# A change to a kernel

A Trainium2 kernel in raw Bass. Each change is traced through the code before it is run; then its result is given, and at the end why.

## The inputs

From the reference program:

~~~python
D_MODEL = 1024
BATCH = 1
SEQ = 2048
DEPTH = 2
DEC_BATCH = 8
DEC_SEQ = 1
PAST_LEN = 2048
PAGE_SIZE = 128
N_A = DEPTH // 2
N_B = DEPTH - N_A
N_HEADS = 16
HEAD_DIM = 64
N_KV = 2
GROUP = N_HEADS // N_KV
D_MAIN = N_HEADS * HEAD_DIM
D_RNN = D_MAIN
N_BLOCKS = 16
BLOCK_W = D_RNN // N_BLOCKS
CONV_W = 4
LRU_C = 8.0
WINDOW = 128
ROPE_THETA = 10000.0
N_MEM = 256
MEM_HEADS = 4
MEM_HD = 128
D_MEMW = MEM_HEADS * MEM_HD
D_IN = 2 * D_MAIN + 2 * D_MEMW
D_CAT = D_MAIN + D_MEMW
EPS = 1e-6
NEG = -1e30
kernel_name = "hawk_yoco_swa_sink_memxattn_step"
_drawn_inputs = setup_inputs
def setup_inputs(seed: int = 0) -> dict:
    key = jax.random.key(seed)
    ks = jax.random.split(key, 25)
    nrm = jax.random.normal
    a0 = jax.random.uniform(ks[20], (N_A, D_RNN), minval=0.9, maxval=0.999)
    return {
        'x_prompt': nrm(ks[0], (BATCH, SEQ, D_MODEL), jnp.float32),
        'x_sample': nrm(ks[1], (DEC_BATCH, DEC_SEQ, D_MODEL), jnp.float32),
        'cache_mem_k': nrm(ks[2], (DEPTH, DEC_BATCH, N_MEM, MEM_HEADS, MEM_HD), jnp.float32),
        'cache_mem_v': nrm(ks[3], (DEPTH, DEC_BATCH, N_MEM, MEM_HEADS, MEM_HD), jnp.float32),
        'state_lru_h': 0.5 * nrm(ks[4], (N_A, DEC_BATCH, D_RNN), jnp.float32),
        'state_conv': nrm(ks[5], (N_A, DEC_BATCH, CONV_W - 1, D_RNN), jnp.float32),
        'cache_win_k': nrm(ks[6], (DEC_BATCH, WINDOW, N_KV, HEAD_DIM), jnp.float32),
        'cache_win_v': nrm(ks[7], (DEC_BATCH, WINDOW, N_KV, HEAD_DIM), jnp.float32),
        'mem_prompt': nrm(ks[8], (BATCH, N_MEM, D_MODEL), jnp.float32),
        'norm_g': 1.0 + 0.05 * nrm(ks[9], (DEPTH, D_MODEL), jnp.float32),
        'w_in': nrm(ks[10], (DEPTH, D_MODEL, D_IN), jnp.float32) * D_MODEL ** -0.5,
        'w_out': nrm(ks[11], (DEPTH, D_CAT, D_MODEL), jnp.float32) * D_CAT ** -0.5,
        'mem_norm_g': 1.0 + 0.05 * nrm(ks[12], (DEPTH, D_MODEL), jnp.float32),
        'w_mem_kv': nrm(ks[13], (DEPTH, D_MODEL, 2 * D_MEMW), jnp.float32) * D_MODEL ** -0.5,
        'conv_w': nrm(ks[14], (N_A, CONV_W, D_RNN), jnp.float32) * CONV_W ** -0.5,
        'conv_b': 0.02 * nrm(ks[15], (N_A, D_RNN), jnp.float32),
        'lru_wa': nrm(ks[16], (N_A, N_BLOCKS, BLOCK_W, BLOCK_W), jnp.float32) * BLOCK_W ** -0.5,
        'lru_ba': 0.1 * nrm(ks[17], (N_A, D_RNN), jnp.float32),
        'lru_wx': nrm(ks[18], (N_A, N_BLOCKS, BLOCK_W, BLOCK_W), jnp.float32) * BLOCK_W ** -0.5,
        'lru_bx': 0.1 * nrm(ks[19], (N_A, D_RNN), jnp.float32),
        'lru_lambda': jnp.log(a0) - jnp.log1p(-a0),
        'kv_norm_g': 1.0 + 0.05 * nrm(ks[21], (D_MODEL,), jnp.float32),
        'w_kv': nrm(ks[22], (D_MODEL, 2 * N_KV * HEAD_DIM), jnp.float32) * D_MODEL ** -0.5,
        'sinks': 0.5 * nrm(ks[23], (N_B, N_HEADS), jnp.float32),
        'final_g': 1.0 + 0.05 * nrm(ks[24], (D_MODEL,), jnp.float32),
    }
def setup_inputs(seed=0):
    import zlib
    import numpy as np
    out = dict(_drawn_inputs(seed))
    spreads = {}
    factors = {}
    for name, (base, spread) in spreads.items():
        noise = np.random.default_rng([zlib.crc32(name.encode()), seed]).standard_normal(out[name].shape)
        drawn = base * np.exp(spread * noise) if base else spread * noise
        out[name] = __import__('jax').numpy.asarray(drawn.astype(out[name].dtype))
    for name, factor in factors.items():
        out[name] = (out[name] * factor).astype(out[name].dtype)
    return out
~~~

## The kernel

This version passes the check below. Parts that the changes do not touch are left out, as marked.

~~~python
import numpy as np
import concourse.bass as bass
from concourse import mybir
from contextlib import ExitStack
F32 = mybir.dt.float32
F32R = mybir.dt.float32r
ALU = mybir.AluOpType
ACT = mybir.ActivationFunctionType
AX_X = mybir.AxisListType.X
D = 1024
KT = D // 128
T = 2048
TT = T // 128
NS = 8
TA = T + NS
CH = 512
NCH = T // CH
DIN = 3072
DMEM = 512
CAT = 1536
NI = CAT // 128
NMH = 4
# ... lines 23 to 30 left out
R_CW, R_CB, R_BA, R_BX, R_LAM, R_G, R_KVG, R_MG, R_ST, R_H0, NR = 0, 4, 5, 6, 7, 8, 10, 11, 13, 37, 45
PAIRS = [(i + 16) % 32 for i in range(32)]
PAIRED = [16 * q + 32 * h + i for q in range(2) for h in range(2) for i in range(16)]
class Chain:
    def __init__(self, eng, sem, base=0):
        self.eng, self.sem, self.base, self.n = eng, sem, base, 0
    def link(self, ins):
        ins.then_inc(self.sem, 1)
        self.n += 1
        self.eng.wait_ge(self.sem, self.base + self.n)
class Mem:
    def __init__(self, nc, ctx):
# ... lines 43 to 49 left out
        self.V0 = self.WK + 10048
        self.end = 229344
        def fixed(name, shape, dt=F32):
            place[0] += self.size(shape)
            return self.at(name, shape, place[0] - self.size(shape), dt)
        place = [self.WK]
        self.ident = fixed("ident", [128, 128])
        self.prm = fixed("prm", [128, KT, NR])
        self.dvp = fixed("dvp", [128, KT, 4])
        self.pick = fixed("pick", [128, 128])
        self.tmask = fixed("tmask", [128, 2, 128])
        self.sink_bc = fixed("sink_bc", [128, NH])
        self.sink_col = fixed("sink_col", [128, 1])
# ... lines 63 to 78 stand in the diff
        self.HI3, self.LO3 = self.HI + 3 * q, self.LO + 3 * q
        self.hn = [self.at(f"hn{c}", [128, KT, CH], p) for c, p in enumerate((self.V0, self.V0 + q, self.HI3, self.LO3))]
        s = KT * 256 * 4
        self.w_raw = [self.at(f"w_raw{p}", [128, KT, 256], self.WS + 2 * s * p) for p in range(2)]
        self.w_lo = [self.at(f"w_lo{p}", [128, KT, 256], self.WS + 2 * s * p, F32R) for p in range(2)]
        self.w_hi = [self.at(f"w_hi{p}", [128, KT, 256], self.WS + 2 * s * p + s, F32R) for p in range(2)]
# ... lines 85 to 91 left out
        self.wo_lo = self.at("wo_lo", [128, NI, D], self.LO, F32R)
        self.psum = ctx.enter_context(nc.psum_tensor("bank", [128, 8, 512], F32))
# ... lines 94 to 100 stand in the diff
        return -(-int(np.prod(shape[1:])) * 4 // 32) * 32
    def at(self, name, shape, off, dt=F32):
        size = int(np.prod(shape[1:])) * 4
        assert off + size <= 229344, (name, off + size)
        return self.nc.alloc_sbuf_tensor_at(name, shape, dt, offset=off)
def bc(ap, n):
    return ap.unsqueeze(ap.ndim).broadcast_to(list(ap.shape) + [n])
def start(nc, m, sem, A, outs):
    ld, ids, pr_tr, prm, soft, exp_r = (sem("su_" + s) for s in ("ld", "ids", "tr", "prm", "soft", "exp"))
# ... lines 110 to 114 left out
    V0 = m.V0
    NMK = 8
    SLOT = (0, 1, 2, 3, 0, 1, 4, 1)
    w_raw, w_lo, w_hi = ([*own, *(m.at(f"mk_{n}{p}", [128, KT, 256], o + d, dt) for p, o in enumerate((m.HI + 2 * KT * CH * 4, m.LO + 2 * KT * CH * 4, m.HI3)))]
# ... lines 119 to 130 left out
    rows = m.at("rows", [NR, D], V0 + 45088)
# ... lines 132 to 142 left out
    def sync(s, first_item):
        def load_x(t):
            if t >= 3:
                s.wait_ge(x_y, t - 2)
            src = A["x_prompt"][0, t * 128:(t + 1) * 128, :] if t < TT else A["x_sample"].rearrange("b s d -> (b s) d")
# ... lines 148 to 163 left out
        for r, n, src in srcs:
            s.dma_start(rows[r:r + n, :], src).then_inc(ld, 16)
# ... lines 166 to 191 left out
    def pool(g):
        g.memset(m.ident[:, :], 0.0).then_inc(ids, 1)
        g.memset(m.pick[:, :], 0.0).then_inc(ids, 1)
        g.memset(m.eps, EPS).then_inc(ids, 1)
        g.memset(m.tmask[:, :, :], 0.0).then_inc(ids, 1)
        g.memset(m.neg, NEG).then_inc(ids, 1)
        g.wait_ge(ids, 5)
        g.affine_select(out=m.ident[:, :], in_=m.ident[:, :], compare_op=ALU.not_equal, fill=1.0,
                        base=0, pattern=[[-1, 128]], channel_multiplier=1).then_inc(ids, 1)
        g.affine_select(out=m.pick[:, :], in_=m.pick[:, :], compare_op=ALU.is_ge, fill=1.0,
                        base=0, pattern=[[-1, 128]], channel_multiplier=1).then_inc(ids, 1)
        g.affine_select(out=m.tmask[:, 0, :], in_=m.tmask[:, 0, :], compare_op=ALU.is_ge, fill=1.0,
# ... lines 204 to 209 stand in the diff
                            ALU.subtract).then_inc(mk_lo, 1)
    def scalar(act):
        def memory_hi(l):
            for k in range(KT):
                nc.scalar.activation(hh[l][:, k, :], raw[:, k, :], ACT.Copy, scale=m.prm[:, k, R_MG + l:R_MG + l + 1]).then_inc(mm_hh, 1)
        def weights_hi(i):
            act.wait_ge(mk_ld[SLOT[i]], 16 * nth_in(i))
            nc.scalar.activation(w_hi[SLOT[i]][:, :, :], w_raw[SLOT[i]][:, :, :], ACT.Copy).then_inc(mk_hi, 1)
# ... lines 218 to 230 left out
        def high(t):
            n = n_of(t)
            act.wait_ge(x_tr, t + 1)
            for h in range(2):
                src = m.bank[4 + 2 * (t % 2) + h].rearrange("p (k c) -> p k c", k=4)[:, :, 0:n]
                dst = (m.hi[t // 4][:, 4 * h:4 * h + 4, t % 4 * 128:(t % 4 + 1) * 128] if t < TT else m.xs[:, 4 * h:4 * h + 4, 0:NS])
                nc.scalar.activation(dst, src, ACT.Copy).then_inc(x_hi, 1)
        def natural(i):
# ... lines 239 to 241 left out
            nc.scalar.activation(nat[:, :, :], m.bank[2 + nth_k(i) % 2].rearrange("p (t c) -> p t c", t=2), ACT.Copy).then_inc(mk_na, 1)
# ... lines 243 to 246 left out
        act.wait_ge(ids, 5)
# ... lines 248 to 254 left out
        act.wait_ge(prm, 1)
# ... lines 256 to 275 left out
        nc.scalar.activation(sp[:, 1, :], sp[:, 0, :], ACT.Exp).then_inc(exp_r, 1)
    def vector(v, c):
# ... lines 278 to 284 stand in the diff
            nc.vector.tensor_scalar(xm[:, t, :], xm[:, t, :], st[:, 16 + t:17 + t], None, ALU.mult).then_inc(mm_x, 1)
        def memory_lo(l):
            for k in range(KT):
                v.wait_ge(mm_hh, l * KT + k + 1)
                nc.vector.scalar_tensor_tensor(hl[l][:, k, :], raw[:, k, :], m.prm[:, k, R_MG + l:R_MG + l + 1],
# ... lines 290 to 299 left out
        def low(t):
            n = n_of(t)
            for h in range(2):
                v.wait_ge(x_hi, 2 * t + h + 1)
                src = m.bank[4 + 2 * (t % 2) + h].rearrange("p (k c) -> p k c", k=4)[:, :, 0:n]
                e = slice(4 * h, 4 * h + 4)
# ... lines 306 to 311 stand in the diff
            v.wait_ge(mk_done, i + 1)
            if l == 1 and not is_k(i):
# ... lines 314 to 316 left out
            nc.vector.tensor_copy(dst, m.bank[i % 2].rearrange("p (t c) -> p t c", t=2)).then_inc(mk_ev, 1)
# ... lines 318 to 356 left out
    def tensor(pe):
        def flip(t):
# ... lines 359 to 420 left out
def items(nc, m, sem, l, A, st, prior=None):
    P = f"it{l}_"
# ... lines 423 to 426 left out
    B = {n: 0 for n in names}
    if l == 0:
        S = {n: sem(P + n) for n in names}
        loaded, row_stored = ([sem(f"{P}{n}{p}") for p in range(2)] for n in ("w_loaded", "row_stored"))
        stored = [sem(f"{P}stored{p}") for p in range(4)]
    else:
        S = {n: prior["S"][n] if n in prior["S"] else st[n] if n in st else sem(P + n) for n in names}
        loaded, row_stored, stored = prior["loaded"], prior["row_stored"], prior["stored"]
# ... lines 435 to 438 left out
    loaded_0 = row_stored_0 = 16 * (NI // 2) * l
    stored_0 = [8 * NCH * NI * l] * 2 + [0] * 2
    NG = 2 if l == 0 else 4
    after = lambda n, count: (S[n], B[n] + count)
# ... lines 443 to 445 left out
    V0 = m.V0
# ... lines 447 to 466 left out
    row = m.srow_st
    mx, negm, rs, rinv, es = (m.stat[:, 8 * i:8 * i + 8] for i in range(5))
    sden = m.stat[:, 40:48]
    row_bank = {"kv": S3, "mem": S3, "main": S3 if l == 0 else T1}
    NP = (NI - NMH) // 2
    NW = NI + l
    first = {"kv": 0, "mem": l, "main": l + NMH}
    G = NMH * NCH
    def item(kind, i, p):
        return 2 * i + p + first[kind]
# ... lines 477 to 480 left out
    def before(i, p, c, n=1):
# ... lines 482 to 485 left out
    def load_w(s, w):
        s.dma_start(m.w_raw[w % 2][:, :, :], A["w_items"][l][w]).then_inc(loaded[w % 2], 16)
# ... lines 488 to 492 left out
    gain = lambda w: R_KVG if l == 1 and w == 0 else R_G + l
    halves = (range(0, KT // 2), range(KT // 2, KT))
    def weights_act(act, w, ks=range(KT)):
        act.wait_ge(loaded[w % 2], loaded_0 + 16 * (w // 2 + 1))
        for k in ks:
# ... lines 498 to 503 stand in the diff
                                           m.w_hi[w % 2][:, k, :].bitcast(F32), ALU.mult, ALU.subtract).then_inc(S["w_lo"], 1)
    def project(pe, kind, i, p, b, c, ready=None):
        ps, w = (PB, PG)[b], item(kind, i, p)
        pe.wait_ge(*after("b_free" if b == 0 else "g_free", proj(kind, i, p, c) + 1))
        for k in range(KT):
            if ready and b == 0:
                ready(pe, c, k)
            if b == 0 and c == 0:
                pe.wait_ge(S["w_lo"], B["w_lo"] + KT * w + k + 1)
            a, al = (x[w % 2][:, k, 128 * b:128 * b + 128] for x in (m.w_hi, m.w_lo))
            x, xl = m.hi[c][:, k, :], m.lo[c][:, k, :]
# ... lines 515 to 540 stand in the diff
        nc.scalar.activation(gh[:, :], PG, ACT.Copy, scale=0.5)
        nc.scalar.activation(gth[:, :], PG, ACT.Tanh, scale=0.5).then_inc(S["g_free"], 1)
    def evac_branch(act, kind, i, p, c, dst, scale=1.0):
        act.wait_ge(S["b_done"], B["b_done"] + proj(kind, i, p, c) + 1)
        nc.scalar.activation(dst, PB, ACT.Copy, scale=scale).then_inc(S["b_free"], 1)
    def gate_product(v, kind, i, p, c):
        g = chunk(kind, i, p, c)
        v.wait_ge(S["g_free"], B["g_free"] + proj(kind, i, p, c) + 2)
        if g >= NG:
            v.wait_ge(stored[g % NG], stored_0[g % NG] + 16 * (g // NG))
        nc.vector.scalar_tensor_tensor(gz[g % NG][:, :], gth[:, :], 1.0, gh[:, :], ALU.add, ALU.mult).then_inc(S["gz_free"], 1)
# ... lines 552 to 555 left out
    def store_z(s, kind, i, p, c):
        g = chunk(kind, i, p, c)
        s.wait_ge(S["z_ready"], B["z_ready"] + g + 1)
        s.dma_start(m.z_d[item(kind, i, p) - l, :, c * CH:(c + 1) * CH], gz[g % NG][:, :]).then_inc(stored[g % NG], 16)
    def z_stored(s, g):
        s.wait_ge(stored[g % NG], stored_0[g % NG] + 16 * (g // NG + 1))
    def mem_flip(pe, i, p, c):
        pe.wait_ge(S["p_ready"], B["p_ready"] + chunk("mem", i, p, c) + 1)
# ... lines 564 to 567 left out
    def mem_values(pe, i, p, c):
        pe.wait_ge(S["pta_ready"], B["pta_ready"] + chunk("mem", i, p, c) + 1)
        pe.wait_ge(S["ptv_ready"], B["ptv_ready"] + chunk("mem", i, p, c) + 1)
# ... lines 571 to 573 left out
    def mem_scores(pe, i, p, c):
# ... lines 575 to 578 left out
        pe.wait_ge(S["b_free"], B["b_free"] + proj("mem", i, p, c) + 2)
# ... lines 580 to 583 left out
    def mem_exp(act, i, p, c):
        act.wait_ge(S["m_ready"], B["m_ready"] + chunk("mem", i, p, c) + 1)
# ... lines 586 to 588 left out
    def mem_flip_act(act, i, p, c):
        act.wait_ge(S["t_done"], B["t_done"] + chunk("mem", i, p, c) + 1)
        nc.scalar.activation(PTm[:, 0, :], T0, ACT.Copy).then_inc(S["pta_ready"], 1)
    def mem_flip_dve(v, i, p, c):
        v.wait_ge(S["t_done"], B["t_done"] + chunk("mem", i, p, c) + 1)
        nc.vector.tensor_copy(PTm[:, 1, :], T1).then_inc(S["ptv_ready"], 1)
    def mem_max(v, chn, i, p, c):
        v.wait_ge(S["s_done"], B["s_done"] + chunk("mem", i, p, c) + 1)
# ... lines 597 to 600 left out
    def mem_norm(v, chn, i, p, c):
        v.wait_ge(S["e_done"], B["e_done"] + 4 * (chunk("mem", i, p, c) + 1))
# ... lines 603 to 606 left out
    def mem_result(v, i, p, c):
        v.wait_ge(S["o_done"], B["o_done"] + chunk("mem", i, p, c) + 1)
        gate_result(v, "mem", i, p, c, S2)
    MEM = [(j // 8, j // 4 % 2, j % 4) for j in range(G)]
    def mem_pe(pe, ready=None, between=None):
        for q, (i, p, c) in enumerate(MEM):
# ... lines 613 to 615 left out
            project(pe, "mem", i, p, 1, c)
            if q:
                mem_flip(pe, *MEM[q - 1])
# ... lines 619 to 626 stand in the diff
                if q == 1:
                    act.wait_ge(*(after("wk_out", 32) if l else (st["mk_nst"], 16 * 4)))
                mem_exp(act, *MEM[q - 1])
            evac_branch(act, "mem", i, p, c, qT[:, :])
            if q == 0 and between:
                between(act)
            evac_gate(act, "mem", i, p, c)
            if q:
# ... lines 635 to 642 stand in the diff
            mem_result(v, *MEM[q - 1])
        gate_product(v, "mem", *MEM[q])
        mem_norm(v, chn, *MEM[q])
        mem_flip_dve(v, *MEM[q])
    def mem_dve(v, chn):
        for q, (i, p, c) in enumerate(MEM):
            if c == 0:
                if q == 0:
                    v.wait_ge(*((st["mk_ev"], 8) if l == 0 else after("kv_ld", 32)))
# ... lines 652 to 654 left out
            if c in (2, 3):
                weights_low(v, item("mem", i, p) + 1, halves[c - 2])
    def mem_sp(s):
        for q, (i, p, c) in enumerate(MEM):
# ... lines 659 to 670 stand in the diff
        i, p, c = LRU[q]
        if c == 0:
# ... lines 673 to 681 left out
    def lru_pe(pe):
        for q in range(NL + 1):
# ... lines 684 to 688 left out
                lru_gates(pe, q - 1)
            if q < NL:
# ... lines 691 to 698 stand in the diff
        if c == 0:
            chn.link(nc.scalar.activation(par[:, :], m.dvp[:, 2 * i + p, :], ACT.Copy))
# ... lines 701 to 710 left out
    def lru_act(act, ahead):
        chn = Chain(act, S["ach"])
        for q in range(NL + 2):
# ... lines 714 to 720 left out
            if q < NL:
                c = q % 4
                evac_branch(act, "main", *LRU[q], u_sb[:, 3 + c * CH:3 + (c + 1) * CH])
            if 1 <= q <= NL:
                lru_tanh(act, chn, q - 1)
            ahead(act, q)
            if q < NL:
# ... lines 728 to 735 stand in the diff
        pr = lambda j: m.prm[:, f, j:j + 1]
        u = lambda k: u_sb[:, c * CH + k:c * CH + k + CH]
        v.wait_ge(S["b_free"], B["b_free"] + proj("main", i, p, c) + 2)
        chn.link(nc.vector.tensor_scalar(x, u(0), pr(R_CW), pr(R_CB), ALU.mult, ALU.add))
        chn.link(nc.vector.scalar_tensor_tensor(x, u(1), pr(R_CW + 1), x, ALU.mult, ALU.add))
        chn.link(nc.vector.scalar_tensor_tensor(x, u(2), pr(R_CW + 2), x, ALU.mult, ALU.add))
        nc.vector.scalar_tensor_tensor(x, u(3), pr(R_CW + 3), x, ALU.mult, ALU.add).then_inc(S["uc_ready"], 1)
        if c == NCH - 1:
            nc.vector.tensor_copy(m.out_t[:, f, 1:4], u_sb[:, T:T + 3])
    def lru_root(v, chn, q):
# ... lines 746 to 749 left out
        nc.vector.scalar_tensor_tensor(q2[:, :], a2[:, :], 1.0, tt_[:, :], ALU.add, ALU.mult).then_inc(S["q2_ready"], 1)
# ... lines 751 to 779 left out
    def lru_sp(s, ahead):
        for q in range(NL + 2):
            if q < NL and q % 4 == 0:
# ... lines 783 to 789 stand in the diff
                    load_bd(s, 0, 0)
                if (i, p) != (NP - 1, 1):
# ... lines 792 to 794 left out
            if q == 0:
                store_z(s, "mem", *MEM[-2])
                store_z(s, "mem", *MEM[-1])
# ... lines 798 to 805 stand in the diff
            pe.wait_ge(S["v_ready"], B["v_ready"] + c)
        for t in range(4):
            last = nc.tensor.transpose(T0[:, t * 128:(t + 1) * 128], vT[:, t * 128:(t + 1) * 128], m.ident[:, :])
        last.then_inc(S["v_tr"], 1)
    def kv_pe(pe, ready, free):
        for c in range(NCH):
            project(pe, "kv", 0, 0, 0, c, ready)
            free(pe, c)
# ... lines 814 to 820 stand in the diff
        nc.tensor.transpose(T1[:, 0:128], kT[:, TT * 128:(TT + 1) * 128], m.ident[:, :]).then_inc(S["wk_t"], 1)
    def kv_act(act, behind):
        for c in range(NCH):
# ... lines 824 to 826 left out
            act.wait_ge(S["g_done"], B["g_done"] + c + 1)
            if c:
                act.wait_ge(S["v_tr"], B["v_tr"] + c)
            nc.scalar.activation(vT[:, :], PG, ACT.Copy).then_inc(S["g_free"], 1)
            behind(act, c)
            if c:
# ... lines 833 to 839 stand in the diff
    def kv_end_act(act):
        kv_values(act, NCH - 1)
        act.wait_ge(S["wk_t"], B["wk_t"] + 1)
        nc.scalar.activation(wk[:, :], T1[:, 0:128], ACT.Copy).then_inc(S["wk_r"], 1)
    def kv_dve(v, chn):
        for c in range(NCH):
# ... lines 846 to 850 left out
            nc.vector.tensor_tensor(kT[:, 128 + c * CH:128 + (c + 1) * CH], kraw[:, :], krot[:, :], ALU.add).then_inc(S["k_ready"], 1)
            if c in (2, 3):
                weights_low(v, 1, halves[c - 2])
    def kv_sp(s, outs):
        for c in range(NCH):
# ... lines 856 to 862 stand in the diff
    NQ = NCH * 2 * NP
    ipc = lambda q: (q // 8, q // 4 % 2, q % 4)
    def swa_flip(pe, q):
# ... lines 866 to 873 stand in the diff
        last.then_inc(S["t_done"], 1)
    def swa_scores(pe, q):
        c = q % NCH
        pe.wait_ge(S["q_ready"], B["q_ready"] + q + 1)
        if q:
# ... lines 879 to 885 stand in the diff
        for t in range(4):
            for h in range(2):
                last = nc.tensor.matmul(m.bank[2 + 2 * h + t // 2][:, (t % 2) * 256:(t % 2 + 1) * 256],
# ... lines 889 to 900 left out
    def swa_pe(pe, tail):
        for q in range(NQ + 2):
# ... lines 903 to 912 left out
            if q < NQ:
                project(pe, "main", *ipc(q)[:2], 1, q % 4)
            else:
                tail(pe, q - NQ, 1)
            if q == 0:
# ... lines 918 to 925 stand in the diff
            act.wait_ge(S["t_done"], B["t_done"] + G + q)
        nc.scalar.activation(X[:, :, :], s_cur, ACT.Copy).then_inc(S["x_cur"], 1)
# ... lines 928 to 934 left out
    def swa_act(act, ahead, tail):
        for q in range(NQ + 2):
# ... lines 937 to 948 left out
            if q < NQ:
                evac_gate(act, "main", *ipc(q))
            if q == 0:
                mem_flip_act(act, *MEM[-1])
# ... lines 953 to 960 stand in the diff
            v.wait_ge(S["o_done"], B["o_done"] + G + q)
        for h in range(2):
# ... lines 963 to 967 left out
    def swa_rope(v, chn, q):
        x, y = qraw[:, :], qf[q % 2][:, :]
        v.wait_ge(S["b_free"], B["b_free"] + proj("main", *ipc(q)) + 2)
# ... lines 971 to 976 left out
        nc.vector.tensor_tensor(y, x, y, ALU.add).then_inc(S["q_ready"], 1)
    def swa_max(v, chn, q):
# ... lines 979 to 995 left out
        nc.vector.tensor_tensor(negm.rearrange("p (h t) -> p h t", h=2), mx.rearrange("p (h t) -> p h t", h=2), bc(nsk[p], 4), ALU.min).then_inc(S["m_ready"], 1)
        v.wait_ge(S["m_ready"], B["m_ready"] + G + q + 1)
        nc.vector.tensor_tensor(es.rearrange("p (h t) -> p h t", h=2), negm.rearrange("p (h t) -> p h t", h=2),
                                bc(sk[p], 4), ALU.add).then_inc(S["d_ready"], 1)
    def swa_norm(v, chn, q):
        v.wait_ge(S["e_done"], B["e_done"] + NCH * NMH * 4 + q + 1)
# ... lines 1002 to 1004 left out
        nc.vector.tensor_tensor(X[:, :, :], X[:, :, :], bc(rinv, 128), ALU.mult).then_inc(S["p_ready"], 1)
# ... lines 1006 to 1029 left out
    def swa_sp(s, ahead):
# ... lines 1031 to 1035 left out
                s.wait_ge(S["m_ready"], B["m_ready"] + G)
            s.dma_start(cs[:, :, :], A["rope"][:, :, q % 4 * CH:(q % 4 + 1) * CH]).then_inc(S["cs_ld"], 16)
# ... lines 1038 to 1044 stand in the diff
                store_z(s, "mem", *MEM[-2])
                store_z(s, "mem", *MEM[-1])
            if q + 1 < NQ:
                table(q + 1)
# ... lines 1049 to 1056 stand in the diff
    def free_gate(v):
        v.sem_inc(S["gz_free"], 1)
    def z_all_stored(eng):
        for p in range(NG):
            eng.wait_ge(stored[p], stored_0[p] + 16 * (NCH * NI // NG))
    def rows_all_stored(s):
        for p in range(2):
            s.wait_ge(row_stored[p], row_stored_0 + 16 * ((NW + 1 - p) // 2))
    return dict(S=S, after=after, z_all_stored=z_all_stored, rows_all_stored=rows_all_stored, G=G, NG=NG, NQ=NQ, NW=NW, PB=PB, PG=PG, loaded=loaded, stored=stored, row_stored=row_stored, load_w=load_w, z_stored=z_stored,
                weights_low=weights_low, weights_act=weights_act, free_banks=free_banks, free_gate=free_gate,
                mem_pe=mem_pe, mem_act=mem_act, mem_dve=mem_dve, mem_sp=mem_sp,
                lru_pe=lru_pe, lru_act=lru_act, lru_dve=lru_dve, lru_sp=lru_sp,
                swa_pe=swa_pe, swa_act=swa_act, swa_dve=swa_dve, swa_sp=swa_sp,
                kv_pe=kv_pe, kv_end_pe=kv_end_pe, kv_act=kv_act, kv_end_act=kv_end_act, kv_dve=kv_dve, kv_sp=kv_sp,
                kmt=kmt, vm=vm, zeroed=u_sb if l == 0 else (kT, kV))
def samples(nc, m, sem, l, A, outs, it, prior=None):
    P = f"sm{l}_"
# ... lines 1074 to 1084 stand in the diff
    vb = [m.at(P + f"v{b}", [128, 2, DMEM], places[b]) for b in range(NS)]
    zs_hi, zs_lo = (m.at(P + f"zs{i}", [128, NI, NS], V + 384 * i, F32R) for i in range(2))
    pT = m.at(P + "pT", [128, 2, N], V + 768)
    pr = m.at(P + "pr", [N, M], V + 1024)
    gz = m.at(P + "gz", [128, NI, NS], V + 2048)
    st = m.at(P + "st", [128, 16], V + 2432)
    A6, A7 = m.bank[6], m.bank[7]
    flip = A6[:, 0:2 * NI * NS].rearrange("p (n b s) -> p n b s", n=NI, b=2)
    u = m.bs[:, NMH:NI, :]
    if l == 0:
        gate_ld, gate_uc, gate_d, gate_sum, gate_th, gate_arg, gate_ex, q2_r, q2_sq, st_t, st_e, st_out = (sem(P + s) for s in
# ... lines 1096 to 1100 left out
        R, I = (A7[:, 64 * b:64 * b + 64].rearrange("p (k s) -> p k s", k=KT) for b in range(2))
# ... lines 1102 to 1104 left out
    else:
        win_ld, win_v, win_cs, win_new, win_q, win_sc, win_st, win_tr, win_mx, win_ex, win_pr, win_ptd, win_pt, win_pv, win_out = (sem(P + s) for s in
# ... lines 1107 to 1113 left out
        sT, wp, wpT = (a(n, [128, 128], 4 + k) for k, n in enumerate(("sT", "wp", "wpT")))
        W4, W5 = m.bank[4], m.bank[5]
    def sp(s, step):
        if step == 0:
# ... lines 1118 to 1124 stand in the diff
                for q, w in enumerate(("lru_wa", "lru_wx")):
                    for r in range(2):
# ... lines 1127 to 1132 left out
        if step == 2:
            s.wait_ge(sc_d, n1 + 1)
# ... lines 1135 to 1154 left out
    def pool(g):
        g.wait_ge(rows_tr, n1 + 1)
# ... lines 1157 to 1171 stand in the diff
                pe.wait_ge(gate_ld, 64)
                pe.wait_ge(gate_uc, 1)
# ... lines 1174 to 1187 left out
            pe.wait_ge(k_ld, all_ + 16 * NS)
            pe.wait_ge(rows_ev, n1 + 1)
            pe.wait_ge(qd_r, n1 + 1)
# ... lines 1191 to 1195 left out
        if step == 2:
            pe.wait_ge(pr_r, n1 + 1)
# ... lines 1198 to 1202 left out
            if l == 1:
                pe.wait_ge(win_st, 1)
                nc.tensor.transpose(W4[:, 0:128], sT[:, :], m.ident[:, :]).then_inc(win_tr, 1)
        if step == 3 and l == 1:
            pe.wait_ge(win_pr, 1)
            nc.tensor.transpose(W5[:, 0:128], wp[:, :], m.ident[:, :]).then_inc(win_ptd, 1)
# ... lines 1209 to 1343 left out
def output(nc, m, sem, l, A, outs, it, sm, prior=None):
    P = f"op{l}_"
    V0 = m.V0
    after, NW = it["after"], it["NW"]
# ... lines 1348 to 1356 left out
    if l == 0:
        tr, hev, used, sp_hi, sp_lo, sp_lop, xs_hi, xs_lo = (sem(P + s) for s in "tr hev used sp_hi sp_lo sp_lop xs_hi xs_lo".split())
        last_x = m.at(P + "x", [128, D], V0 + 37888)
        ys = [m.at(P + "y", [128, D], V0 + 33792)]
        xs = m.z_x + [last_x]
        place = lambda t: 2 if t == TT else t % 2
    else:
        fgl = sem(P + "fgl")
        xs = [m.at(P + f"x{i}", [128, D], m.HI3 + 4096 * i) for i in range(2)]
# ... lines 1366 to 1369 left out
    rows = lambda t: 128 if t < TT else NS
# ... lines 1371 to 1373 left out
    bank = lambda t, h: m.bank[6 + h if l == 0 and t == TT else 2 * (t % 2) + h]
# ... lines 1375 to 1382 left out
    def load_w(s, g):
        s.wait_ge(*after("g_done", NCH * (NW - 1) + g + 1))
        s.dma_start(m.wo_raw[:, 4 * g:4 * g + 4, :], A["w_out"][l, 4 * g:4 * g + 4].rearrange("k p n -> p k n")).then_inc(w_ld[g], 16)
    def weights_act(act, g):
        act.wait_ge(w_ld[g], w_0 + 16)
        for k in range(4 * g, 4 * g + 4):
            nc.scalar.activation(m.wo_hi[:, k, :], m.wo_raw[:, k, :], ACT.Copy).then_inc(whi, 1)
# ... lines 1390 to 1392 left out
            g.tensor_tensor(m.wo_lo[:, k, :], m.wo_raw[:, k, :], m.wo_hi[:, k, :].bitcast(F32), ALU.subtract).then_inc(wlo, 1)
    def load_z(s, t):
# ... lines 1395 to 1401 stand in the diff
    def load_x(s, t):
        if l == 1 and t < 2:
            s.wait_ge(*after("g_done", NCH * NW))
# ... lines 1405 to 1409 left out
        s.dma_start(x_of(t)[0:rows(t), :], xsrc(t)).then_inc(x_ld[place(t)], 16)
    def split_act(act, t):
# ... lines 1412 to 1414 left out
        nc.scalar.activation(m.z_hi[slot(t)][:, :, :], m.z_raw[slot(t)][:, :, :], ACT.Copy).then_inc(zhi, 1)
# ... lines 1416 to 1458 left out
    def flipped(act, u):
# ... lines 1460 to 1467 left out
        for h in range(2):
            src = m.bank[4 + h].rearrange("p (k c) -> p k c", k=4)[:, :, 0:rows(u)]
# ... lines 1470 to 1510 left out
    def vector(v, c, last):
        for t in range(TT + 1):
# ... lines 1513 to 1520 left out
            for h in range(2):
                v.wait_ge(mmd, 2 * na + 2 * t + h + 1)
                x = x_of(t)[0:n, h * 512:(h + 1) * 512]
                nc.vector.tensor_tensor(x, x, bank(t, h)[0:n, :], ALU.add).then_inc(xn, 1)
# ... lines 1525 to 1535 left out
    def samples_low(v):
        for h in range(2):
            v.wait_ge(xs_hi, 1)
# ... lines 1539 to 1544 stand in the diff
        if u >= 1:
            pe.wait_ge(hev, u)
        else:
            pe.wait_ge(*after("n_free", NW + 1))
# ... lines 1549 to 1560 left out
    def first(pe, h, ks):
        if 0 in ks:
            if h == 0:
                pe.wait_ge(zlo, nt + 1)
            pe.wait_ge(*after(("b_free", "g_free")[h], NCH * NW + 1))
# ... lines 1566 to 1571 left out
    def half(pe, t, h):
# ... lines 1573 to 1577 left out
        if t == 1 and h == 0:
            pe.wait_ge(*(after("a_ready", 32) if l == 0 else after("m_ready", it["G"] + it["NQ"])))
# ... lines 1580 to 1612 left out
        made.update(flip=flip, flipped=flipped, chunk_act=chunk_act, chunk_low=chunk_low, chunk_ready=chunk_ready, samples_low=samples_low,
                    sp_lo=sp_lo, sp_lop=sp_lop, xs_lo=xs_lo)
    return made
def build(nc, A, outs):
    with ExitStack() as ctx:
        m = Mem(nc, ctx)
        sem = lambda name: nc.alloc_semaphore(name=name)
        A["mem_v"] = outs["mem_v"]
        st = start(nc, m, sem, A, outs)
        st.update(soft_n=23, xs_ready=(st["x_lo"], TT + 1))
# ... lines 1623 to 1755 left out
def columns(l):
    mem = [np.concatenate([np.arange(128) + o + 128 * j for o in (2 * D, 2 * D + DMEM)]) for j in range(NMH)]
# ... lines 1758 to 1764 left out
def kernel(**inputs):
# ... lines 1766 to 1781 left out
    for name, a in laid.items():
        arrays[f"in_{name}"] = a
        A[name] = nc.dram_tensor(f"in_{name}", a.shape, mybir.dt.from_np(a.dtype), kind="ExternalInput").ap()
# ... lines 1785 to 1793 left out
~~~

## The check

Each version is built for the chip and then run in the instruction-level simulator with its race detector on. The run must end, and the outputs must be finite and agree with the reference within bounds. A version can fail by a data race, a semaphore race, a deadlock, NaN or inf, wrong values, a read of memory that it has not written, or a refusal by the build. The simulator fills memory that was never written with NaN and refuses most reads of bytes that still belong to an earlier tile. The race detector takes semaphore waits and drains, with what follows from them, as order. Queue order serves between TensorE's matmuls and transposes, except in the row-tile case below; on another engine it does not order a compute instruction's write after an earlier compute instruction's read, whatever the distance. It also counts as data races, when nothing orders them, two engines on one PSUM bank and 32-partition quadrant, reads included; two matmuls from different row tiles of one tiling mode into one bank and quadrant; and two Pool instructions in which different Q7 cores both read or both write the same 16 partitions, the cores being counted from each operand's start partition. A wait on an engine's compute instruction covers its earlier compute instructions. Most reads of SBUF or PSUM bytes last written under another tensor's name are refused, padding included.

## Change 1, to the kernel above

~~~diff
--- before.py
+++ after.py
@@ -63,16 +63,15 @@
         pair = fixed("eps_neg", [128, 2])
         self.eps, self.neg = pair[:, 0:1], pair[:, 1:2]
         self.stat = fixed("stat", [128, 64])
-        self.bs = fixed("bs", [128, NI, NS])
-        self.gth_s = fixed("gth_s", [128, NI, NS])
-        self.gh_s = fixed("gh_s", [128, NI, NS])
         self.zs = fixed("zs", [128, NI, NS])
         self.out_t = fixed("out_t", [128, KT, 20])
         self.lru_par = fixed("lru_par", [128, 4])
-        self.srow_st = [fixed(f"srow_st{p}", [2 * NS, 256]) for p in range(2)]
+        self.srow_st = [fixed(f"srow_st{p}", [128, 256]) for p in range(2)]
         self.xs = fixed("xs", [128, KT, 2 * NS], F32R)
-        self.twin = fixed("twin", [2 * NS, NS])
+        self.xsg = fixed("xsg", [128, KT, 32])
+        self.twin = fixed("twin", [128, NS])
         assert place[0] <= self.V0, place[0] - self.V0
+        self.bs, self.gth_s, self.gh_s = (self.at(n, [128, NI, NS], self.V0 + 43008 + 384 * i) for i, n in enumerate(("bs", "gth_s", "gh_s")))
         q = KT * CH * 4
         self.hi = [self.at(f"x_hi{c}", [128, KT, CH], self.HI + q * c, F32R) for c in range(NCH)]
         self.lo = [self.at(f"x_lo{c}", [128, KT, CH], self.LO + q * c, F32R) for c in range(NCH)]
@@ -94,7 +93,7 @@
         self.bank = [self.psum[:, i, :] for i in range(8)]
         self.z_d = nc.dram_tensor("z_scratch", (NI, 128, T), F32).ap()
         self.x1_d = nc.dram_tensor("x1_scratch", (TA, D), F32).ap()
-        self.srow_d = nc.dram_tensor("srow_scratch", (2 * NS, 2 * CAT + 256), F32).ap()
+        self.srow_d = nc.dram_tensor("srow_scratch", (128, 2 * CAT + 256), F32).ap()
         self.kmt_d = nc.dram_tensor("kmt_scratch", (128, NMH * M), F32).ap()
     @staticmethod
     def size(shape):
@@ -204,6 +203,7 @@
                         base=0, pattern=[[1, 128]], channel_multiplier=-1).then_inc(ids, 1)
         g.affine_select(out=m.tmask[:, 1, :], in_=m.tmask[:, 1, :], compare_op=ALU.is_gt, fill=1.0,
                         base=0, pattern=[[-1, 128]], channel_multiplier=1).then_inc(ids, 1)
+        g.memset(m.xsg[:, :, :], 0.0).then_inc(ids, 1)
         for i in range(NMK):
             g.wait_ge(mk_hi, i + 1)
             g.tensor_tensor(w_lo[SLOT[i]][:, :, :], w_raw[SLOT[i]][:, :, :], w_hi[SLOT[i]][:, :, :].bitcast(F32),
@@ -278,7 +278,9 @@
         v.wait_ge(pr_tr, 1)
         nc.vector.tensor_copy(m.prm[:, :, :], pp[:, :, 0:NR]).then_inc(prm, 1)
         v.wait_ge(ids, 6)
-        nc.vector.tensor_tensor(m.twin[:, :], m.ident[0:2 * NS, 0:NS], m.ident[0:2 * NS, NS:2 * NS], ALU.add)
+        c.link(nc.vector.tensor_tensor(m.twin[:, :], m.ident[:, 0:NS], m.ident[:, NS:2 * NS], ALU.add))
+        for j in range(1, 4):
+            c.link(nc.vector.tensor_tensor(m.twin[:, :], m.twin[:, :], m.ident[:, 32 * j:32 * j + NS], ALU.add))
         v.wait_ge(mm_ss, 3)
         c.link(nc.vector.reciprocal(st[:, 16:18], st[:, 14:16]))
         for t in range(2):
@@ -306,6 +308,9 @@
                 at = slice(t % 4 * 128, (t % 4 + 1) * 128)
                 dst, hi = ((m.lo[t // 4][:, e, at], m.hi[t // 4][:, e, at]) if t < TT else (m.xs[:, e, NS:2 * NS], m.xs[:, e, 0:NS]))
                 i = nc.vector.tensor_tensor(dst, src, hi.bitcast(F32), ALU.subtract)
+                if t == TT:
+                    v.wait_ge(ids, 10)
+                    i = nc.vector.tensor_tensor(m.xsg[:, e, 0:NS], src, bc(m.prm[:, e, R_G], NS), ALU.mult)
             i.then_inc(x_lo, 1)
         def memory_evac(i):
             l, pair = i // 4, i % 2
@@ -498,6 +503,8 @@
             nc.scalar.activation(m.w_hi[w % 2][:, k, :], m.w_raw[w % 2][:, k, :], ACT.Copy,
                                  scale=m.prm[:, k, gain(w):gain(w) + 1]).then_inc(S["w_hi"], 1)
     def weights_low(v, w, ks=range(KT)):
+        if w and 0 in ks:
+            v.wait_ge(S["n_done"], B["n_done"] + w + 1)
         for k in ks:
             v.wait_ge(S["w_hi"], B["w_hi"] + KT * w + k + 1)
             nc.vector.scalar_tensor_tensor(m.w_lo[w % 2][:, k, :], m.w_raw[w % 2][:, k, :], m.prm[:, k, gain(w):gain(w) + 1],
@@ -515,26 +522,37 @@
             for q, (s_, r_) in enumerate(((a, x), (a, xl), (al, x))):
                 last = nc.tensor.matmul(ps, s_, r_, start=(k == 0 and q == 0), stop=(k == KT - 1 and q == 2))
         last.then_inc(S["b_done" if b == 0 else "g_done"], 1)
-    def project_samples(pe, kind, i, p):
-        ps, w = row_bank[kind], item(kind, i, p)
+    def project_samples(pe, kind, w):
+        ps = row_bank[kind][:, 256 * (w % 2):256 * (w % 2) + 256]
+        if w >= 1:
+            pe.wait_ge(S["n_free"], B["n_free"] + w)
         if w == 0:
             pe.wait_ge(*st["xs_ready"])
-        pe.wait_ge(S["n_free"], B["n_free"] + w + 1)
-        for k in range(KT):
-            for t in (m.w_hi, m.w_lo):
-                last = nc.tensor.matmul(ps[0:2 * NS, 0:256], m.xs[:, k, :], t[w % 2][:, k, :],
-                                        start=(k == 0 and t is m.w_hi), stop=(k == KT - 1 and t is m.w_lo))
+            for k in range(KT):
+                for t in (m.w_hi, m.w_lo):
+                    last = nc.tensor.matmul(ps[0:2 * NS, :], m.xs[:, k, :], t[0][:, k, :],
+                                            start=(k == 0 and t is m.w_hi), stop=(k == KT - 1 and t is m.w_lo))
+        else:
+            pe.wait_ge(loaded[w % 2], loaded_0 + 16 * (w // 2 + 1))
+            for k in range(KT):
+                j = 32 * (k % 4)
+                last = nc.tensor.matmul(ps[j:j + 32, :], m.xsg[:, k, :], m.w_raw[w % 2][:, k, :], start=(k < 4), stop=(k >= 4))
         last.then_inc(S["n_done"], 1)
-    def evac_samples(act, kind, i, p):
-        w = item(kind, i, p)
+    def evac_samples(act, kind, w):
+        n = 2 * NS if w == 0 else 128
         if w >= 2:
             act.wait_ge(row_stored[w % 2], row_stored_0 + 16 * (w // 2))
         act.wait_ge(S["n_done"], B["n_done"] + w + 1)
-        nc.scalar.activation(row[w % 2][:, :], row_bank[kind][0:2 * NS, 0:256], ACT.Copy).then_inc(S["n_free"], 1)
-    def store_samples(s, kind, i, p):
+        nc.scalar.activation(row[w % 2][0:n, :], row_bank[kind][0:n, 256 * (w % 2):256 * (w % 2) + 256], ACT.Copy).then_inc(S["n_free"], 1)
+    def store_samples(s, kind, w):
+        n = 2 * NS if w == 0 else 128
+        s.wait_ge(S["n_free"], B["n_free"] + w + 2)
+        s.dma_start(m.srow_d[0:n, 256 * w:256 * w + 256], row[w % 2][0:n, :]).then_inc(row_stored[w % 2], 16)
+    def of_samples(do, eng, kind, i, p):
         w = item(kind, i, p)
-        s.wait_ge(S["n_free"], B["n_free"] + w + 2)
-        s.dma_start(m.srow_d[:, 256 * w:256 * w + 256], row[w % 2][:, :]).then_inc(row_stored[w % 2], 16)
+        for u in (0, 1) if w == 0 else (w + 1,):
+            if u < NW:
+                do(eng, kind, u)
     def evac_gate(act, kind, i, p, c):
         act.wait_ge(S["g_done"], B["g_done"] + proj(kind, i, p, c) + 1)
         act.wait_ge(S["gz_free"], B["gz_free"] + chunk(kind, i, p, c) + 1)
@@ -619,8 +637,8 @@
             mem_scores(pe, i, p, c)
             if q:
                 mem_values(pe, *MEM[q - 1])
-            if c == NCH - 1:
-                project_samples(pe, "mem", i, p)
+            if c == 1:
+                of_samples(project_samples, pe, "mem", i, p)
     def mem_act(act, between=None):
         for q, (i, p, c) in enumerate(MEM):
             if q:
@@ -635,8 +653,8 @@
                 mem_flip_act(act, *MEM[q - 1])
             if c in (1, 2):
                 weights_act(act, item("mem", i, p) + 1, halves[c - 1])
-            if c == NCH - 1:
-                evac_samples(act, "mem", i, p)
+            if c == 1:
+                of_samples(evac_samples, act, "mem", i, p)
     def mem_head(v, chn, q):
         mem_max(v, chn, *MEM[q])
         if q:
@@ -659,12 +677,12 @@
             if c == 0:
                 w = item("mem", i, p)
                 if w >= 1:
-                    s.wait_ge(S["n_done"], B["n_done"] + w)
+                    s.wait_ge(S["g_done"], B["g_done"] + NCH * w)
                     load_w(s, w + 1)
             if q >= 2:
                 store_z(s, "mem", *MEM[q - 2])
-            if c == NCH - 1:
-                store_samples(s, "mem", i, p)
+            if c == 1:
+                of_samples(store_samples, s, "mem", i, p)
     LRU = [(j // 8, j // 4 % 2, j % 4) for j in range(2 * NP * NCH)]
     NL = len(LRU)
     def lru_gates(pe, q):
@@ -691,8 +709,8 @@
                 project(pe, "main", *LRU[q][:2], 1, q % 4)
             if q == 0:
                 mem_values(pe, *MEM[-1])
-            if q < NL and q % 4 == 3:
-                project_samples(pe, "main", *LRU[q][:2])
+            if q < NL and q % 4 == 1:
+                of_samples(project_samples, pe, "main", *LRU[q][:2])
     def lru_tanh(act, chn, q):
         i, p, c = LRU[q]
         par = m.lru_par
@@ -728,8 +746,8 @@
                 evac_gate(act, "main", *LRU[q])
             if q == 0:
                 mem_flip_act(act, *MEM[-1])
-            if q < NL and q % 4 == 3:
-                evac_samples(act, "main", *LRU[q][:2])
+            if q < NL and q % 4 == 1:
+                of_samples(evac_samples, act, "main", *LRU[q][:2])
     def lru_conv(v, chn, q):
         i, p, c = LRU[q]
         f, x = 2 * i + p, uc[q % 2][:, :]
@@ -783,7 +801,7 @@
                 i, p, c = LRU[q]
                 w = item("main", i, p)
                 if w + 1 < NW:
-                    s.wait_ge(S["n_done"], B["n_done"] + w)
+                    s.wait_ge(S["g_done"], B["g_done"] + NCH * w)
                     load_w(s, w + 1)
                 if q == 0:
                     s.wait_ge(S["p_ready"], B["p_ready"] + G)
@@ -798,8 +816,8 @@
             if q >= 2:
                 store_z(s, "main", *LRU[q - 2])
             ahead(s, q)
-            if q < NL and q % 4 == 3:
-                store_samples(s, "main", *LRU[q][:2])
+            if q < NL and q % 4 == 1:
+                of_samples(store_samples, s, "main", *LRU[q][:2])
     def kv_flip(pe, c):
         pe.wait_ge(S["g_free"], B["g_free"] + c + 2)
         if c:
@@ -814,7 +832,8 @@
             project(pe, "kv", 0, 0, 1, c)
             if c:
                 kv_flip(pe, c - 1)
-        project_samples(pe, "kv", 0, 0)
+            if c == 1:
+                of_samples(project_samples, pe, "kv", 0, 0)
     def kv_end_pe(pe):
         kv_flip(pe, NCH - 1)
         pe.wait_ge(S["k_ready"], B["k_ready"] + NCH)
@@ -833,7 +852,8 @@
                 kv_values(act, c - 1)
             if c in (1, 2):
                 weights_act(act, 1, halves[c - 1])
-        evac_samples(act, "kv", 0, 0)
+            if c == 1:
+                of_samples(evac_samples, act, "kv", 0, 0)
     def kv_values(act, c):
         act.wait_ge(S["v_tr"], B["v_tr"] + c + 1)
         nc.scalar.activation(kV[:, 4 * c + 1:4 * c + 5, :], T0.rearrange("p (t e) -> p t e", t=4), ACT.Copy).then_inc(S["v_ready"], 1)
@@ -856,7 +876,8 @@
             if c:
                 s.wait_ge(S["k_ready"], B["k_ready"] + c)
             s.dma_start(kcs[:, :, :], A["rope"][:, :, c * CH:(c + 1) * CH]).then_inc(S["kc_ld"], 16)
-        store_samples(s, "kv", 0, 0)
+            if c == 1:
+                of_samples(store_samples, s, "kv", 0, 0)
         s.wait_ge(S["wk_r"], B["wk_r"] + 1)
         s.dma_start(outs["wk_p"][0].rearrange("w g d -> w (g d)"), wk[:, :]).then_inc(S["wk_out"], 16)
         s.dma_start(outs["wv_p"][0].rearrange("w g d -> w (g d)"), kV[:, TT, :]).then_inc(S["wk_out"], 16)
@@ -866,8 +887,8 @@
         pe.wait_ge(S["p_ready"], B["p_ready"] + G + q + 1)
         if q:
             pe.wait_ge(S["z_ready"], B["z_ready"] + G + q)
-        if q % 4 == 2:
-            pe.wait_ge(S["n_free"], B["n_free"] + NMH + 1 + q // 4 + 2)
+        if q % 4 == 0 and q < NQ - 4:
+            pe.wait_ge(S["n_free"], B["n_free"] + NMH + q // 4 + 4)
         for h in range(2):
             for t in range(4):
                 last = nc.tensor.transpose((T0, T1)[h][:, t * 128:(t + 1) * 128], X[:, 4 * h + t, :], m.ident[:, :])
@@ -879,7 +900,7 @@
             pe.wait_ge(S["m_ready"], B["m_ready"] + G + q)
         else:
             pe.wait_ge(S["z_ready"], B["z_ready"] + G)
-            pe.wait_ge(S["n_free"], B["n_free"] + NMH + 2)
+            pe.wait_ge(S["n_free"], B["n_free"] + NMH + 3)
             pe.wait_ge(S["zeros"], B["zeros"] + 2)
             pe.wait_ge(S["k_ready"], B["k_ready"] + NCH)
             pe.wait_ge(S["v_ready"], B["v_ready"] + NCH)
@@ -918,8 +939,8 @@
                 mem_values(pe, *MEM[-1])
             if q >= 2:
                 swa_values(pe, q - 2)
-            if q < NQ and q % 4 == 3:
-                project_samples(pe, "main", *ipc(q)[:2])
+            if q < NQ and q % 4 == 1:
+                of_samples(project_samples, pe, "main", *ipc(q)[:2])
     def swa_current(act, q):
         act.wait_ge(S["s_done"], B["s_done"] + G + q + 1)
         if q:
@@ -953,8 +974,8 @@
                 act.wait_ge(S["o_done"], B["o_done"] + G)
             if q % 4 in (1, 2) and q < NQ - 4:
                 weights_act(act, item("main", *ipc(q)[:2]) + 1, halves[q % 4 - 1])
-            if q < NQ and q % 4 == 3:
-                evac_samples(act, "main", *ipc(q)[:2])
+            if q < NQ and q % 4 == 1:
+                of_samples(evac_samples, act, "main", *ipc(q)[:2])
     def swa_weights(v, q):
         v.wait_ge(S["t_done"], B["t_done"] + G + q + 1)
         if q:
@@ -1038,7 +1059,7 @@
         for q in range(NQ + 2):
             if q < NQ and q % 4 == 0 and q < NQ - 4:
                 w = item("main", *ipc(q)[:2])
-                s.wait_ge(S["n_done"], B["n_done"] + w)
+                s.wait_ge(S["g_done"], B["g_done"] + NCH * w)
                 load_w(s, w + 1)
             if q == 0:
                 table(0)
@@ -1049,8 +1070,8 @@
             ahead(s, q)
             if q >= 2:
                 store_z(s, "main", *ipc(q - 2))
-            if q < NQ and q % 4 == 3:
-                store_samples(s, "main", *ipc(q)[:2])
+            if q < NQ and q % 4 == 1:
+                of_samples(store_samples, s, "main", *ipc(q)[:2])
     def free_banks(act):
         for n in ("b_free", "g_free", "n_free"):
             act.sem_inc(S[n], 1)
@@ -1074,11 +1095,11 @@
     names = "rows_ld rows_tr rows_ev k_ld v_ld qd_zero qd_r sc_d mx_r ex_d pr_r pt_d pt_e pv_d zs_r".split()
     signals = {n: sem(P + n) for n in names} if l == 0 else prior["signals"]
     rows_ld, rows_tr, rows_ev, k_ld, v_ld, qd_zero, qd_r, sc_d, mx_r, ex_d, pr_r, pt_d, pt_e, pv_d, zs_r = (signals[n] for n in names)
-    one, all_, n1, nz = 16 * l, 16 * NS * l, l, 3 * l
+    one, all_, n1, nz = 32 * l, 16 * NS * l, l, 3 * l
     N = NMH * NS
     V, H = m.V0 + 50176, m.V0 + (16384 if l == 0 else 32768)
     NR_ = NI + l
-    rows = m.at(P + "rows", [2 * NS, 256 * NR_], H)
+    rows = m.at(P + "rows", [128, 256 * NR_], H)
     qd = m.at(P + "qd", [128, N * N], H)
     places = [(m.HI3, m.LO3)[b // 4] + 4096 * (b % 4) if l == 0 else m.V0 + 4096 * b for b in range(NS)]
     kb = [m.at(P + f"k{b}", [128, NMH, M], places[b]) for b in range(NS)]
@@ -1118,7 +1139,8 @@
             it["rows_all_stored"](s)
             s.wait_ge(*it["after"]("z_ready", NI * NCH))
             it["z_all_stored"](s)
-            s.dma_start(rows[:, :], m.srow_d[:, 0:256 * NR_]).then_inc(rows_ld, 16)
+            s.dma_start(rows[0:2 * NS, 0:256], m.srow_d[0:2 * NS, 0:256]).then_inc(rows_ld, 16)
+            s.dma_start(rows[:, 256:256 * NR_], m.srow_d[:, 256:256 * NR_]).then_inc(rows_ld, 16)
             for b in range(NS):
                 s.dma_start(kb[b][:, :, :], A["cache_mem_k"][l, b]).then_inc(k_ld, 16)
             if l == 0:
@@ -1157,15 +1179,17 @@
         g.memset(qd[:, :], 0.0).then_inc(qd_zero, 1)
     def pe(pe, step):
         if step == 0:
-            pe.wait_ge(rows_ld, one + 16)
+            pe.wait_ge(rows_ld, one + 32)
             pe.wait_ge(*it["after"]("z_ready", NI * NCH))
             for n in range(NI):
                 for b in range(2):
                     o = 256 * (n + l) + 128 * b
-                    last = nc.tensor.matmul(flip[:, n, b, :], rows[:, o:o + 128], m.twin[:, :], start=True, stop=True)
+                    e = 128 if o >= 256 else 2 * NS
+                    last = nc.tensor.matmul(flip[:, n, b, :], rows[0:e, o:o + 128], m.twin[0:e, :], start=True, stop=True)
             if l == 1:
-                nc.tensor.matmul(A6[:, 192:192 + NS], rows[:, 0:128], m.twin[:, :], start=True, stop=True)
-                last = nc.tensor.matmul(A7[0:NS, 256:384], m.twin[:, :], rows[:, 128:256], start=True, stop=True)
+                e = 2 * NS
+                nc.tensor.matmul(A6[:, 192:192 + NS], rows[0:e, 0:128], m.twin[0:e, :], start=True, stop=True)
+                last = nc.tensor.matmul(A7[0:NS, 256:384], m.twin[0:e, :], rows[0:e, 128:256], start=True, stop=True)
             last.then_inc(rows_tr, 1)
         if step == 1:
             if l == 0:
@@ -1395,7 +1419,7 @@
         if t % 4 == 0:
             it["z_stored"](s, NCH * (NI - 1) + t // 4)
         if t < 2:
-            s.wait_ge(*after("n_done", NW - 1 + t))
+            s.wait_ge(*after("g_done", NCH * (NW - 1 + t)))
         else:
             s.wait_ge(mmd, 2 * na + 2 * (t - 1))
         s.dma_start(m.z_raw[slot(t)][:, :, :], m.z_d[:, :, t * 128:(t + 1) * 128].rearrange("k p t -> p k t")).then_inc(z_ld[t % 2], 16)
@@ -1539,6 +1563,8 @@
             e = slice(4 * h, 4 * h + 4)
             i = nc.vector.tensor_tensor(m.xs[:, e, NS:2 * NS], m.bank[4 + h].rearrange("p (k c) -> p k c", k=4)[:, :, 0:NS],
                                         m.xs[:, e, 0:NS].bitcast(F32), ALU.subtract)
+            i = nc.vector.tensor_tensor(m.xsg[:, e, 0:NS], m.bank[4 + h].rearrange("p (k c) -> p k c", k=4)[:, :, 0:NS],
+                                        bc(m.prm[:, e, R_G + 1], NS), ALU.mult)
         i.then_inc(xs_lo, 1)
     def flip(pe, u):
         pe.wait_ge(yn, na + u + 1)
~~~

### Trace

**Step 1. The hunks in order.**
- Mem: `bs`, `gth_s` and `gh_s` leave the fixed area for V0+43008, V0+43392 and V0+43776. `srow_st` and `twin` grow to 128 partitions, and `xsg` [128, 8, 32] is new. `srow_d` has 128 rows.
- start.pool: memset of `xsg`, a tenth `ids`.
- start.vector: `twin` is built by four linked adds. `low(16)` also writes `xsg`, scaled by R_G.
- `weights_low`: a wait on `n_done` for w of at least 1.
- `project_samples`: halves of the row bank by w%2. For w of at least 1 it uses raw fp32 weights, in four column strips.
- `evac_samples`, `store_samples`: same halves, 128 rows. `of_samples` is new, with u=(0, 1) at w=0 and otherwise w+1.
- mem, lru, kv and swa: calls move from c=3 to c=1. `load_w` waits on `g_done`.
- swa: the `n_free` constants change.
- samples: `rows` has 128 partitions, two loads, counts of 32, and partition extent `e`.
- output: `load_z` waits on `g_done`. `samples_low` rewrites `xsg`.

**Step 2. Fixed space.** In bytes: ident 512, prm 1440, dvp 128, pick 512, tmask 1024, sink_bc 64, sink_col 32, pair 32, stat 256, zs 384, out_t 640, lru_par 32, srow 2048, xs 512, xsg 1024, twin 32. That makes 8672 of 10048. The hunk removes 1152 and adds 1024, so the area shrinks by 128.

**Step 3. Do the moved `bs` buffers meet another tile?** They cover V0+43008 to V0+44160. At l=1, `rows` starts at V0+32768 and is 13*1024=13312 bytes long, to V0+46080, so they overlap. PE reads `rows` until `rows_tr`. `bs` holds results evacuated from `flip`, which exist only after that. The evacuation lines are left out, so their wait is not shown. At l=0, `rows` ends at V0+28672 and `last_x` at V0+41984, both clear.

**Step 4. `twin` and its arithmetic.** After `v.wait_ge(ids, 6)` ident is complete: five memsets plus its affine_select. The adds are linked, so each is ordered after the previous. For rows 0..15, twin sums the hi and lo rows. For rows 32j..32j+7 it picks the strip. Rows 8..15 of strip 0 also carry ones, but `xsg[:, k, 8:32]` is zero, so those product rows are zero. Values agree.

**Step 5. `xsg` before its read.** The memset is the tenth increment (5, then ident, pick, two tmask, xsg), and `v.wait_ge(ids, 10)` covers it. `i.then_inc(x_lo, 1)` rides on the last `xsg` write. PE waits on `xs_ready` at w=0 and then runs w=1. At l=1 item 0 is kv with hi/lo weights carrying R_KVG; items 1 and up use `xsg` with R_G+1. The gains match.

**Step 6. Raw weights against the in-place low part.** `w_lo` shares the bytes of `w_raw`. `project_samples` for w reads raw at c=1 of item w-1. `weights_low(v, w, halves[0])` runs at c=2 and now waits for `n_done` of w+1, so every raw read is over. `weights_act` only reads raw. `load_w(w+1)` after `g_done` of 4w refills the slot of w-1, whose projections are all finished. For w=2: g_done 4, then the load of item 2, then project_samples(2) at c=1 of item 1 waits on `loaded`. No cycle appears.

**Step 7. Strip accumulation.** k=0..3 use start on strips 0, 32, 64 and 96, and k=4..7 accumulate there. The Trainium skill's PSUM page says first_mm clears bits per bank and quadrant and leaves the data. So the four groups are independent, and the other half's finished values survive. Operands are 32 columns and a 32-aligned output start, which is legal.

**Step 8. Is the row bank free when PE writes it?** The old line waited for `n_free` of w+1: one from `free_banks` plus w evacuations, so item w-1 was out. The new line is `if w >= 1: pe.wait_ge(S["n_free"], B["n_free"] + w)`. Evacuation of u lifts the count to u+2, which `store_samples` confirms. So a count of w proves only evacuation w-2.
Run l=0, first item, c=1. `of_samples` has w=0 and so u=0, then u=1, both with kind "mem" and hence bank S3.
- PE: u=0 writes S3[0:16, 0:256] and raises n_done to 1. u=1 waits for n_free of 1, which `free_banks` alone gives, and for `loaded[1]` of 16, the item 1 load. It then writes S3[j:j+32, 256:512] for j=0..96.
- ACT: `evac_samples` u=0 waits for n_done of 1 and reads S3[0:16, 0:256].
Nothing orders the ACT read with the matmuls of u=1. Their columns are disjoint, but the bank is one and quadrant 0 is shared.

**Step 9. Can another wait close it?** Between the two calls in `of_samples` PE executes only the waits just listed. `loaded[1]` comes from a DMA whose issue does not depend on evacuation 0. ACT's read cannot precede n_done 1, and PE goes on at once after that increment. ACT's read is not ordered after u=1 either, since n_done of 2 is not awaited. The PSUM page says that two engines on one bank and quadrant collide even at disjoint columns. The check counts it as a data race.

**Step 10. Other trips.** At l=1, kv repeats this with u=0 and u=1 in S3. For u=2 the preceding evacuation is four chunks back. ACT does it before the next chunks' `b_free` increments, and PE waits on those in `project`, so it is ordered. The halving by w%2 protects bytes only, not the bank.

**Step 11. swa constants.** project_samples of main item 0 now handles w=6, whose evacuation gives 8 = NMH+4, as the flip at q=0 waits. The scores wait of NMH+3=7 covers u=5. Both close.

**Step 12. Samples loads.** `rows` columns 0:256 hold 16 rows and are read with e=16. The others hold 128. Two DMAs give 32 per layer, matching `one + 32`. No unwritten rows are read.

**Step 13. Weighing.** Step 8 holds on every schedule, as no wait orders the pair, and it arises in the first item of layer 0. The unseen order in step 3 ranks behind it. The forecast is a PSUM bank conflict on S3 between PE's samples matmul for item 1 and ACT's evacuation of item 0.

Verdict before the run: it fails with a data race (chance of passing: 6 in 100).

### Result

The version failed with a data race.

~~~text
PsumBankConflict: PSUM bank conflict (core 0): Activation READ(bank) and the earlier PE WRITE(bank) both use PSUM bank 5, partitions 0-31, and nothing orders them: the earlier instruction is PE instruction #695 and engine Activation is only synchronized with PE instructions through #690.
Prior Instruction I-8349 :  PE Matmult out=[dt.float32@bank_set+2816:[[4096, 32], [1, 256]]] in=[dt.float32@w_raw1_82_set+1024:[[2048, 128], [1, 256]], dt.float32@xsg_64_set+128:[[256, 128], [1, 32]]] start_tensor_calc=False stop_tensor_calc=True tile_size=(128, 32) tile_position=(0, 0) 
Current Instruction I-1404 : ACT Activation wait:S[it0_n_done]>=1 out=[dt.float32@srow_st0_61_set:[[256, 16], [1, 256]]] in=[dt.float32@bank_set+2560:[[4096, 16], [1, 256]], 0, 1, 0] func=ActivationFunctionType.Copy  update:S[it0_n_free]++1
~~~

## Trying a fix

Step 8 found this fault. Bank 5 is its S3: PE #695 is the last strip-0 matmul of `u=1`, from `w_raw1`, while ACT's `it0_n_done>=1` read of 16 rows reaches only PE #690. One repair is to make PE await evacuation `w-1`, and `free_banks` for `w=0`: count `w + 1`.

~~~diff
--- before.py
+++ after.py
@@ -525,6 +525,5 @@
     def project_samples(pe, kind, w):
         ps = row_bank[kind][:, 256 * (w % 2):256 * (w % 2) + 256]
-        if w >= 1:
-            pe.wait_ge(S["n_free"], B["n_free"] + w)
+        pe.wait_ge(S["n_free"], B["n_free"] + w + 1)
         if w == 0:
             pe.wait_ge(*st["xs_ready"])
~~~

For u=1 PE now needs a count of 2: one from `free_banks` and one from evacuation 0. ACT reaches that evacuation at c=1 with only n_done 1 from the samples, so no circle appears; kv is alike, and main item u=6 waits for 7, already given. Strips, halves and stores keep their counts. What remains is a second fault behind the first, most likely in left-out lines around the moved `bs` buffers or the earlier loads. Chance of passing: 77 in 100.

The patched version passed the check.

The check passes with PE's second group held behind the first evacuation; the patched version was not run on a chip. This cures the fault. It gives up the overlap of the u=1 matmuls with ACT's evacuation of u=0, in layer 0 and in kv. For w=0 and later items the count mostly restates order that `project`'s waits already bring. No printed place needs the same mend, and no hunk was tested alone.

## Why change 1 failed

The deciding rule is on the Trainium skill's PSUM page and in the check: two engines may not use one bank and quadrant unordered, even at disjoint columns. Before the change the line waited for `w + 1`, which put evacuation w-1 ahead of each samples group. By the PSUM page a chip would be harmed if the accesses overlap: status 1004, and the read may return wrong data.

The trace in hindsight. Step 8 decided it, and step 9 showed that no printed wait closes it. Recounted: 8672 bytes of 10048; `n_free` reaches u+2 after evacuation u, so 8 for u=6 and 7 for u=5; tenth `ids`. Step 9's claim that the load of item 1 does not depend on evacuation 0 rests on left-out lines. Step 6's order and step 11's place of `swa_flip` in the loop are also partly unprinted. The doubt in step 3 about `bs` under `rows` at l=1 is settled for the simulator, since the patched version keeps that placement and passes. The kv repeat in step 10 was not reached by the failing run; the patched version's wait covers it too.

To carry over. When a change issues two PSUM groups back to back and splits one bank into halves, recount whether the second group's wait covers the other engine's read of the first. Disjoint columns of one bank and quadrant do not help.
